# A change to a kernel

A Trainium2 kernel in raw Bass. Each change is traced through the code before it is run; then its result is given, and at the end why.

## The inputs

From the reference program:

~~~python
D_MODEL = 1024
BATCH = 1
SEQ = 256
DEPTH = 2
DEC_BATCH = 8
DEC_SEQ = 4
PAST_LEN = 2048
PAGE_SIZE = 128
N_GDN_HEADS = 4
GDN_HEAD_DIM = 128
GDN_WIDTH = N_GDN_HEADS * GDN_HEAD_DIM
GDN_CONV_WIDTH = 4
GDN_CHUNK = 64
CONF_WIDTH = D_MODEL - GDN_WIDTH
CONF_GROUPS = 4
CONF_KERNEL = 31
D_FF_DENSE = 2816
N_EXPERTS = 8
TOP_K = 2
D_FF_EXPERT = 3584
MOE_BLOCK = 128
N_DENSE_LAYERS = (DEPTH + 1) // 2
N_MOE_LAYERS = DEPTH // 2
N_MOD = 6
RMS_EPS = 1e-6
LN_EPS = 1e-5
QKV_WIDTH = 3 * GDN_WIDTH
IN_WIDTH = QKV_WIDTH + GDN_WIDTH + 2 * N_GDN_HEADS + 2 * CONF_WIDTH
kernel_name = "hybrid_gdn_conformer_adaln_moe_step"
~~~

The reference program's inputs, by name, type and shape:

~~~text
x_prompt: float32 [1, 256, 1024]
x_sample: float32 [8, 4, 1024]
c_prompt: float32 [1, 1024]
c_sample: float32 [8, 1024]
state_gdn: float32 [2, 8, 4, 128, 128]
state_gdn_conv: float32 [2, 8, 3, 1536]
state_conf_conv: float32 [2, 8, 30, 512]
w_ada: float32 [2, 1024, 6144]
b_ada: float32 [2, 6144]
g_norm1: float32 [2, 1024]
g_norm2: float32 [2, 1024]
w_in: float32 [2, 1024, 3080]
w_gdn_conv: float32 [2, 4, 1536]
a_log: float32 [2, 4]
dt_bias: float32 [2, 4]
g_gdn_out: float32 [2, 128]
w_conf_dw: float32 [2, 31, 512]
b_conf_dw: float32 [2, 512]
g_conf_ln: float32 [2, 512]
b_conf_ln: float32 [2, 512]
w_out: float32 [2, 1024, 1024]
w_ff_gate: float32 [1, 1024, 2816]
w_ff_up: float32 [1, 1024, 2816]
w_ff_down: float32 [1, 2816, 1024]
w_router: float32 [1, 1024, 8]
b_router: float32 [1, 8]
w_exp_gate: float32 [1, 8, 1024, 3584]
w_exp_up: float32 [1, 8, 1024, 3584]
w_exp_down: float32 [1, 8, 3584, 1024]
g_final: float32 [1024]
~~~

## The kernel

This version passes the check below. Parts that the changes do not touch are left out, as marked.

~~~python
from contextlib import ExitStack
import numpy as np
import concourse.bass as bass
from concourse import mybir
F32 = mybir.dt.float32
F32R = mybir.dt.float32r
I32 = mybir.dt.int32
ACT = mybir.ActivationFunctionType
ALU = mybir.AluOpType
AX = mybir.AxisListType
P = 128
D = 1024
KD = D // P
DEPTH = 2
TP, NB, TD = 256, 8, 4
TS = NB * TD
T = TP + TS
NC_ = 1 + NB
H = 4
# ... lines 20 to 22 left out
CT = 4
MODS = 6
FT = 2816 // P
NE = 8
FC = 3584 // 512
# ... lines 28 to 32 left out
UNIT = 2048
NRAW, NSPLIT, LEAD = 6, 3, 2
N_ADA, N_IN, N_OUT, N_UP, N_DOWN = 24, 12, 4, FT, FT * KD // 16
# ... lines 36 to 38 left out
ADA_HEAD = [(0, m) for m in range(M_FIRST)]
_rest = [(0, m) for m in range(M_FIRST, M_ADA)] + [(1, m) for m in range(M_FIRST)]
ADA_BEHIND = [dict(zip(range(N_IN), _rest)),
              dict(zip((0, 1, 3, 4, 6, 7, 9, 10), [(1, m) for m in range(M_FIRST, M_ADA)]))]
SEQUENCE = [("ada", l, 2 * m + half) for l, m in ADA_HEAD for half in range(2)]
for _l in range(DEPTH):
    for _i in range(N_IN):
        SEQUENCE.append(("in", _l, _i))
        if _i in ADA_BEHIND[_l]:
            SEQUENCE += [("ada", ADA_BEHIND[_l][_i][0], 2 * ADA_BEHIND[_l][_i][1] + half) for half in range(2)]
    SEQUENCE += [("out", _l, _i) for _i in range(N_OUT)]
    if _l == 0:
        SEQUENCE += [("up", 0, _i) for _i in range(N_UP)] + [("down", 0, _i) for _i in range(N_DOWN)]
PLACE = {key: u for u, key in enumerate(SEQUENCE)}
# ... lines 53 to 63 stand in the diff
def in_unit(l, i):
    return PLACE["in", l, i]
def ada_unit_of(l, v):
    return PLACE["ada", l, v]
# ... lines 68 to 70 left out
_conf = [[COL_U + c * P, COL_G + c * P] for c in range(CT)]
IN_COLS = _conf[0] + _conf[1] + [m * P for m in range(QKV_T)] + [COL_Z + h * P for h in range(H)] + _conf[2] + _conf[3]
CONV_POOL = 2 * H
COLUMNS_IN = 316
def taps_in(l, i):
    done = sum(taps_in(l, j) for j in range(i)) if i else 0
    want = ((8, 3) if l == 0 else (10, 5))[I_QKV + H + 1 <= i < I_QKV + H + 1 + H] if i else 0
    return min(want, 2 * CK - done)
# ... lines 79 to 140 left out
class Steps:
    def __init__(self, eng, sem, at=0, extra=None):
        self.eng, self.sem, self.n, self.extra = eng, sem, at, extra
    def __call__(self, instruction):
        self.n += 1
        instruction.then_inc(self.sem, 1)
        self.eng.wait_ge(self.sem, self.n if self.extra is None else self.extra + self.n)
def later(value, it=None, per=0):
    return value if it is None else it * per + value
def program(nc, units, x_in, c_in, par_in, const_in, gdn_in, qst_in, cst_in,
            y_out, gdnp_out, gdns_out, qst_out, cst_out):
    ctx = ExitStack()
    with ctx:
        base = (nc.sbuf_base + 63) // 64 * 64
        room = nc.sbuf_usable_end - base - 64
        ctx.enter_context(nc.sbuf_tensor("arena", [P, room // 4], F32))
# ... lines 157 to 164 left out
        raw = [keep(f"raw{i}", UNIT) for i in range(NRAW)]
        whi = [keep(f"whi{i}", UNIT, F32R) for i in range(NSPLIT)]
        wlo = [keep(f"wlo{i}", UNIT, F32R) for i in range(NSPLIT)]
# ... lines 168 to 189 left out
        yc = at("yc", r0 + 55296, CT * T)
        qpad = at("qpad", r0 + 59904, QKV_T * QPAD)
        cpad = at("cpad", r0 + 75040, CT * CPAD)
        oall = at("oall", r0 + 84480, H * T)
# ... lines 194 to 225 left out
        ps = ctx.enter_context(nc.psum_tensor("ps", [P, 8, 512], F32))
# ... lines 227 to 237 left out
        def pc(name, lo=0, n=None):
            a, b = PCOL[name]
            return par[:, a + lo:(b if n is None else a + lo + n)]
        def cc(name, rows=P, cols=None):
            a, b = CCOL[name]
            return con[0:rows, a:(b if cols is None else a + cols)]
        def kt(t, n=KD):
            return t[:, :].rearrange("p (k t) -> p k t", k=n)
        x3, hi3, lo3, hf3, sq3 = kt(x), kt(h_hi), kt(h_lo), kt(hf), kt(sq)
        qp3, cp3 = kt(qpad, QKV_T), kt(cpad, CT)
# ... lines 248 to 250 left out
            return m9[:, :, 1:NC_].unsqueeze(3).to_broadcast([P, m9.shape[1], NB, TD])
        mod3 = [m[:, :].rearrange("p (s k c) -> p s k c", s=MODS, k=KD) for m in mod]
        gain3 = [g[:, :].rearrange("p (k c) -> p k c", k=KD) for g in gain]
        sem = lambda name: ctx.enter_context(nc.semaphore(name))
# ... lines 255 to 261 stand in the diff
        tap_prompt, taps_ready, taps_summed = sem("tap_prompt"), sem("taps_ready"), sem("taps_summed")
        dve_step, act_step = sem("dve_step"), sem("act_step")
        cs_ready, cstat_ready, expa_ready = sem("cs_ready"), sem("cstat_ready"), sem("expa_ready")
        row_ready, modT_ready, mod_ready = sem("row_ready"), sem("modT_ready"), sem("mod_ready")
        x_ready, sq_ready, ss_ready, rstd_ready = sem("x_ready"), sem("sq_ready"), sem("ss_ready"), sem("rstd_ready")
        hf_ready, hhi_ready, hlo_ready = sem("hf_ready"), sem("hhi_ready"), sem("hlo_ready")
        pad_ready, ab_done, ab_copied, conv_done = sem("pad_ready"), sem("ab_done"), sem("ab_copied"), sem("conv_done")
        silu_done = sem("silu_done")
        pool_step, pconv_done, psilu_done = sem("pool_step"), sem("pconv_done"), sem("psilu_done")
        qsq_ready, qss_ready, qrs_ready, qn_ready = sem("qsq_ready"), sem("qss_ready"), sem("qrs_ready"), sem("qn_ready")
        cmean_done, cent_ready, csq_ready, css_ready = sem("cmean_done"), sem("cent_ready"), sem("csq_ready"), sem("css_ready")
        crs_ready, cn_ready, cy_ready = sem("crs_ready"), sem("cn_ready"), sem("cy_ready")
        beta_ready, abs_ready, sp_ready, g_ready = sem("beta_ready"), sem("abs_ready"), sem("sp_ready"), sem("g_ready")
        cum_ready, eg_ready, beg_ready = sem("cum_ready"), sem("eg_ready"), sem("beg_ready")
        gb_ready, mm1_done, er_ready, diff_ready, dexp_ready, dmask_ready = (
            sem(n) for n in ("gb_ready", "mm1_done", "er_ready", "diff_ready", "dexp_ready", "dmask_ready"))
        A_ready, qk_ready, at_done, at_copied, linit_ready = (
            sem(n) for n in ("A_ready", "qk_ready", "at_done", "at_copied", "linit_ready"))
        mt_ready, pm_done, pm_copied, q_done, l_ready = (
            sem(n) for n in ("mt_ready", "pm_done", "pm_copied", "q_done", "l_ready"))
        kv_done, kv_ready, w_done, nw_ready, qd_ready = (
            sem(n) for n in ("kv_done", "kv_ready", "w_done", "nw_ready", "qd_ready"))
        vn_done, vn_ready, o_done, o_copied, s_done, s_ready = (
# ... lines 285 to 292 stand in the diff
        tokT_done, tok_hi_ready, tok_lo_ready, lg_done, lsub_ready, lexp_ready = (
            sem(n) for n in ("tokT_done", "tok_hi_ready", "tok_lo_ready", "lg_done", "lsub_ready", "lexp_ready"))
        sel_ready, pos_done, npass_ready, posT_done, posT_ready = (
            sem(n) for n in ("sel_ready", "pos_done", "npass_ready", "posT_done", "posT_ready"))
        psel_ready, gx_done, gx_copied, gt_done, gw_done, hthi_ready, htlo_ready, ptsel_ready = (
            sem(n) for n in ("psel_ready", "gx_done", "gx_copied", "gt_done", "gw_done", "hthi_ready", "htlo_ready", "ptsel_ready"))
        eg_gate, eg_prod, eT_done, eahi_ready, ealo_ready = (
            sem(n) for n in ("eg_gate", "eg_prod", "eT_done", "eahi_ready", "ealo_ready"))
        yhi_ready, ylo_ready, scat_done, facc_added, pass_step = (
# ... lines 302 to 326 stand in the diff
        block = ctx.enter_context(nc.Block())
        @block.sync
        def _(sp):
            sp.dma_start(cs[:, :], c_in).then_inc(c_loaded, 16)
            def load(u, index, it=None, per=0, first=False):
                at_ = sp.snap(index * (P * UNIT)) if it is not None else index * (P * UNIT)
# ... lines 333 to 338 stand in the diff
                sp.dma_start(raw[u % NRAW][:, :], src).then_inc(raw_in[u % NRAW], 16)
            flat = units.rearrange("u p n -> (u p n)")
            for u in range(NRAW):
                load(u, u, first=True)
                if u == 1:
                    sp.dma_start(con[:, :], const_in).then_inc(con_loaded, 16)
                    sp.dma_start(x[:, :], x_in).then_inc(x_loaded, 16)
                if u == 3:
                    sp.dma_start(par[:, :], par_in).then_inc(par_loaded, 16)
            for u in range(NRAW, U_MOE + NRAW):
                load(u, u)
            sp.wait_ge(npass_ready, 1)
            n_pass = sp.value_load(npass_i[0:1, 0:1], min_val=1, max_val=3)
            with sp.Fori(0, n_pass) as p_:
                with sp.Fori(0, NE) as e_:
                    for k in range(PER_EXPERT):
                        load(U_MOE + NRAW + k, e_ * PER_EXPERT + (U_MOE + NRAW + k), p_ * NE + e_, PER_EXPERT)
            def landed(u):
                return sp.snap(n_pass * (NE * PER_EXPERT // NRAW * 16) + 16 * (u // NRAW + 1))
            sp.wait_ge(raw_in[U_MOE % NRAW], landed(U_MOE))
            sp.wait_ge(y_ready, 1)
            sp.dma_start(y_out[:, 0:KD * T // 2], hf[:, 0:KD * T // 2]).then_inc(y_sent, 16)
            last = landed(U_MOE + 1)
            assert U_MOE % NRAW == NRAW - 1
            for u in range(U_MOE + 1, U_MOE + NRAW):
                sp.wait_ge(raw_in[u % NRAW], last)
            sp.dma_start(y_out[:, KD * T // 2:], hf[:, KD * T // 2:]).then_inc(y_sent, 16)
            sp.wait_ge(y_sent, 32)
        @block.gpsimd
        def _(pool):
# ... lines 369 to 400 left out
            for l in range(DEPTH):
# ... lines 402 to 407 left out
                pool.dma_start(cp3[:, :, CSAMP:CPAD], cst_in[l].rearrange("p (m s) -> p m s", m=CT)).then_inc(pads_in, 16)
# ... lines 409 to 411 left out
                if l:
                    pool.wait_ge(o_ready, l)
                for c in range(CT):
                    bank, use, _ = tiles[(("in", l), CONF_UNITS[c], 0)]
                    pool.wait_ge(bank_free[bank], use + 1)
                    if c or l:
                        pool.wait_ge(taps_summed, CT * l + c)
# ... lines 419 to 449 left out
            pool.wait_ge(st_out, 64 * DEPTH)
# ... lines 451 to 458 left out
            pool.wait_ge(p_out, 16 * DEPTH)
        @block.scalar
        def _(act):
            step = Steps(act, act_step)
            def split_hi(s, it=None, per=0):
                u = unit_of(s)
                act.wait_ge(raw_in[u % NRAW], later(16 * (u // NRAW + 1), it, per // NRAW * 16))
                if s >= NSPLIT:
                    act.wait_ge(unit_used, later(s - NSPLIT + 1, it, per))
                act.activation(whi[s % NSPLIT][:, :], raw[u % NRAW][:, :], ACT.Copy).then_inc(hi_split, 1)
# ... lines 469 to 472 left out
            def wait_tile(key, it=None, per=0):
# ... lines 474 to 476 left out
            def row_copy(l, m, place, bank):
                n = ADA_AT[ada_unit_of(l, 2 * m + 1)]
                act.wait_ge(ada_used, n + 1)
                act.activation(modrow[place][n // 2 % 3][:, :], ps[:, bank, :], ACT.Copy).then_inc(row_ready, 1)
            def rsqrt(out, in_, scale, eps, done):
                step(act.activation(out, in_, ACT.Ln, bias=cc(eps), scale=scale))
                act.activation(out, out, ACT.Exp, scale=-0.5).then_inc(done, 1)
# ... lines 484 to 493 left out
            def round_h(n):
                for half in range(2):
                    ks = slice(4 * half, 4 * half + 4)
                    act.wait_ge(hf_ready, 2 * n + half + 1)
                    act.activation(hi3[:, ks], hf3[:, ks], ACT.Copy).then_inc(hhi_ready, 1)
            def silu_tile(l, m):
                if m < CONV_POOL:
                    act.wait_ge(pconv_done, CONV_POOL * l + m + 1)
                    src, done = pconv[m % 2], psilu_done
                else:
                    act.wait_ge(conv_done, H * l + m - CONV_POOL + 1)
                    src, done = ctmp[:, (m % 2) * COLUMNS_IN:(m % 2 + 1) * COLUMNS_IN], silu_done
                act.activation(kt(qkv, QKV_T)[:, m, 0:TP], src[:, 0:TP], ACT.Silu)
                act.activation(seqs(kt(qkv, QKV_T)[:, m]),
                               src[:, QSAMP:QSAMP + NB * QSEG].rearrange("p (b s) -> p b s", s=QSEG)[:, :, 0:TD],
                               ACT.Silu).then_inc(done, 1)
            def project_in(l):
                for i in range(N_IN):
                    if i - 1 in ADA_BEHIND[l]:
                        row_copy(*ADA_BEHIND[l][i - 1], 1, 5 + (i - 1) % 2)
                    if i in CONF_UNITS:
                        c = CONF_UNITS.index(i)
                        bank = wait_tile((("in", l), i, 1))
                        if c:
                            ub, uu, _ = tiles[(("in", l), CONF_UNITS[c - 1], 0)]
                            act.wait_ge(bank_free[ub], uu + 1)
                        act.activation(sg[:, 0:T], ps[:, bank, 0:T], ACT.Sigmoid).then_inc(bank_free[bank], 1)
                    elif i < I_Z:
                        if i == I_QKV:
                            act.wait_ge(pads_in, 32 * (l + 1))
                        for s in range(2):
                            m = 2 * (i - I_QKV) + s
                            bank = wait_tile((("in", l), i, s))
                            act.activation(qp3[:, m, CW - 1:QSAMP], ps[:, bank, 0:TP], ACT.Copy)
                            act.activation(qp3[:, m, QSAMP:QPAD].rearrange("p (b s) -> p b s", s=QSEG)[:, :, CW - 1:QSEG],
                                           seqs(ps[:, bank]), ACT.Copy).then_inc(bank_free[bank], 1)
                    else:
                        for s in range(2):
                            bank = wait_tile((("in", l), i, s))
                            act.activation(kt(zs, H)[:, 2 * (i - I_Z) + s], ps[:, bank, 0:T], ACT.Silu)\
                                .then_inc(bank_free[bank], 1)
                    if i >= 4:
# ... lines 536 to 542 stand in the diff
                src = gg[0:n, blk_i * H:(blk_i + 1) * H].unsqueeze(2).to_broadcast([n, H, P])
                act.activation(heads(blk[b]["MT"], n, P), src, ACT.Copy).then_inc(gb_ready, 1)
            def block_start(l, b, blk_i, n):
                act.wait_ge(mm1_done, 3 * l + blk_i + 1)
# ... lines 547 to 552 left out
            def copy_at(l, b, blk_i, n):
                act.wait_ge(at_done, 3 * l + blk_i + 1)
                act.activation(heads(blk[b]["AT"], n, n), bank_heads(b, n, n), ACT.Copy).then_inc(at_copied, 1)
            def copy_pm(l, b, n, q):
                act.wait_ge(pm_done, 13 * l + q + 1)
                act.activation(heads(blk[b]["PM"], n, n), bank_heads(2 + b, n, n), ACT.Copy).then_inc(pm_copied, 1)
            def scale_kv(l, b, blk_i, n, kd, first):
                act.wait_ge(kv_done, 3 * l + blk_i + 1)
                for bank, dst, scale in ((first, blk[b]["da"], bEG), (b, kd, cut(small, 84, 12)), (2 + b, blk[b]["AT"], beta)):
                    for h in range(H):
                        c = blk_i * H + h
                        last = act.activation(heads(dst, n, P)[:, h], bank_heads(bank, n, P)[:, h], ACT.Copy,
                                              scale=scale[0:n, c:c + 1])
                last.then_inc(kv_ready, 1)
            def negate_w(l, b, blk_i, n):
                act.wait_ge(w_done, 2 * l + blk_i + 1)
                act.activation(heads(blk[b]["PM"], P, n), bank_heads(4 + b, P, n), ACT.Copy, scale=-1.0)\
                    .then_inc(nw_ready, 1)
            def copy_vn(l, b, blk_i, n, dst, bank):
                act.wait_ge(vn_done, 3 * l + blk_i + 1)
                act.activation(heads(dst, n, P), bank_heads(bank, n, P), ACT.Copy).then_inc(vn_ready, 1)
# ... lines 574 to 586 left out
            def square_out(l, blk_i, cols):
                act.wait_ge(o_copied, 3 * l + blk_i + 1)
                act.activation(kt(osq, H)[:, :, cols], kt(oall, H)[:, :, cols], ACT.Square).then_inc(osq_ready, 1)
            def mixer(l):
# ... lines 591 to 630 left out
                for s in range(2):
                    act.activation(swq[:, s * H * TS:(s + 1) * H * TS].rearrange("p (n t) -> p n t", t=TD),
                                   ps[:, 4, 0:2 * H * TS].rearrange("p (n s t) -> p n s t", s=2, t=TD)[:, :, s],
                                   ACT.Copy).then_inc(swq_copied, 1)
# ... lines 635 to 641 left out
                act.wait_ge(oss_ready, 2 * l + 1)
# ... lines 643 to 645 left out
                act.activation(kt(ors, H)[:, :, 0:TP], kt(ors, H)[:, :, 0:TP], ACT.Exp, scale=-0.5).then_inc(ors_ready, 1)
                scale_kv(l, 0, 2, TS, blk[1]["MT"], 4)
                act.wait_ge(cn_ready, 2 * l + 2)
                for c in range(CT):
                    last = act.activation(kt(yc, CT)[:, c], kt(yc, CT)[:, c], ACT.Silu, bias=pc(f"bln{l}", c, 1),
# ... lines 651 to 664 stand in the diff
                           cs[:, :].rearrange("p (k c) -> p k c", k=KD), ACT.Silu).then_inc(cstat_ready, 1)
            squares(0)
            row_copy(*ADA_HEAD[0], 0, 4)
            row_copy(*ADA_HEAD[1], 0, 5)
# ... lines 669 to 671 left out
            for l in range(DEPTH):
                a, _ = PCOL[f"alog{l}"]
                act.activation(par[:, a:a + 12], par[:, a:a + 12], ACT.Exp).then_inc(expa_ready, 1)
            row_copy(*ADA_HEAD[2], 0, 6)
            split_hi(0)
            row_copy(*ADA_HEAD[3], 0, 4)
            round_h(0)
# ... lines 679 to 686 stand in the diff
                split_hi(S_UP + i + LEAD, it, 6)
                bank, use, (s, v) = tiles[("up", i, 0)]
                act.wait_ge(s, later(v, it, 6))
                ub, uu, _ = tiles[("up", i, 1)]
# ... lines 691 to 693 left out
                dst = act_hi[:, i * T:(i + 1) * T] if it is None else act_hi[:, bass.ds(it * (6 * T) + i * T, T)]
                act.activation(dst, ctmp[:, (i % 2) * 316:(i % 2) * 316 + T], ACT.Copy).then_inc(ahi_ready, 1)
# ... lines 696 to 700 left out
                up(c)
            for i in range(N_DOWN):
                split_hi(S_DOWN + i + LEAD)
            norm(2)
# ... lines 705 to 712 stand in the diff
            act.activation(ex, lg, ACT.Exp).then_inc(lexp_ready, 1)
            for b in range(3):
                n = TS if b == 2 else P
                if b == 2:
                    act.wait_ge(pad_ready, DEPTH + 1)
                act.wait_ge(tokT_done, b + 1)
                act.activation(tok_hi[0:n, b * D:(b + 1) * D].rearrange("p (a n) -> p a n", a=2),
                               ps[0:n, 2 * b:2 * b + 2, :], ACT.Copy).then_inc(tok_hi_ready, 1)
            act.wait_ge(npass_ready, 1)
            n_pass = act.value_load(npass_i[0:1, 0:1], min_val=1, max_val=3)
            def gather(g, q, part, bank=7):
                if part < 2:
                    act.wait_ge(gx_done, g * 2 + part + 1)
                    act.activation(xe[:, part * 512:(part + 1) * 512], ps[:, bank, :], ACT.Copy).then_inc(gx_copied, 1)
                elif part < 4:
                    act.wait_ge(gt_done, g * 2 + part - 1)
                    act.activation(ht_hi[q][:, (part - 2) * 512:(part - 1) * 512], ps[:, bank, :], ACT.Copy).then_inc(hthi_ready, 1)
            with act.Fori(0, n_pass) as p_:
                for part in range(4):
                    gather(p_ * (NE + 1), 0, part, part)
                with act.Fori(0, NE // 2) as pair:
                    for q in range(2):
                        it = p_ * NE + pair * 2 + q
                        def round_hidden(c):
                            act.wait_ge(eT_done, it * FC + c + 1)
                            act.activation(at_hi[:, :], ps[:, 4, :], ACT.Copy).then_inc(eahi_ready, 1)
                        for k, (kind, c, half) in enumerate(expert_units()):
                            split_hi(S_MOE + k + LEAD, it, PER_EXPERT)
                            if kind == "g" and half:
                                act.wait_ge(unit_used, later(S_MOE + k + 1, it, PER_EXPERT))
# ... lines 743 to 752 left out
                        act.wait_ge(unit_used, later(S_MOE + PER_EXPERT, it, PER_EXPERT))
# ... lines 754 to 757 left out
        def _(dve):
            step = Steps(dve, dve_step)
            def split_lo(s, it=None, per=0):
                dve.wait_ge(hi_split, later(s + 1, it, per))
                dve.tensor_tensor(wlo[s % NSPLIT][:, :], raw[unit_of(s) % NRAW][:, :], whi[s % NSPLIT][:, :].bitcast(F32),
                                  ALU.subtract).then_inc(lo_split, 1)
# ... lines 764 to 767 left out
            def wait_tile(key, it=None, per=0):
# ... lines 769 to 783 left out
            def norm(n):
# ... lines 785 to 802 left out
                for half in range(2):
                    ks = slice(4 * half, 4 * half + 4)
                    dve.wait_ge(hhi_ready, 2 * n + half + 1)
                    dve.tensor_tensor(lo3[:, ks], hf3[:, ks], hi3[:, ks].bitcast(F32), ALU.subtract).then_inc(hlo_ready, 1)
            def conf_taps(l, first, end):
                for n in range(first, end):
# ... lines 809 to 817 left out
                    dve.wait_ge(tap_prompt, l * CT * CK + n)
                    dve.scalar_tensor_tensor(y, cp3[:, c, j:j + TP], w, y, ALU.mult, ALU.add).then_inc(tap_prompt, 1)
            def sample_taps(l, c):
                dve.wait_ge(taps_ready, CT * l + c + 1)
# ... lines 822 to 838 left out
            def fill(l, n):
                n = min(n, CT * CK - taps[0])
                conf_taps(l, taps[0], taps[0] + n)
                taps[0] += n
            def project_in(l):
                taps[0] = 0
                for i in range(N_IN):
# ... lines 846 to 854 left out
                    if i in CONF_UNITS:
                        c = CONF_UNITS.index(i)
                        bank = wait_tile((("in", l), i, 0))
                        gb, gu, _ = tiles[(("in", l), i, 1)]
                        dve.wait_ge(bank_free[gb], gu + 1)
# ... lines 860 to 866 stand in the diff
                dve.tensor_copy(ab[:, 0:16], ps[:, 4, 0:16])
                dve.tensor_copy(ab[0:TS, 16:24], ps[0:TS, 4, 16:24]).then_inc(ab_copied, 1)
            def decay_rates(l):
                dve.wait_ge(ab_copied, l + 1)
# ... lines 871 to 881 left out
            def differences(l, b, blk_i, n):
                dve.wait_ge(er_ready, 3 * l + blk_i + 1)
                for dst, clip in (("da", ALU.max), ("dq", ALU.min)):
                    for h in range(H):
                        last = dve.tensor_scalar(heads(blk[b][dst], n, n)[:, h], bank_heads(b, n, n)[:, h],
                                                 gcs[0:n, blk_i * H + h:blk_i * H + h + 1], 0.0, ALU.subtract, clip)
# ... lines 888 to 897 left out
            def inverse_start(l, b, blk_i, n):
# ... lines 899 to 905 left out
                dve.tensor_tensor(LT, wide("ident"), LT, ALU.subtract).then_inc(linit_ready, 1)
            def inverse_level(l, b, n, q, s, final):
# ... lines 908 to 916 left out
                dve.tensor_tensor(half(LT, 1), half(LT, 1), half(ps[0:n, 6 + b, 0:H * n], 1), ALU.subtract).then_inc(l_ready, 1)
# ... lines 918 to 930 left out
            def center_conf(l, t):
                y = kt(yc, CT)[:, 2 * t:2 * t + 2]
                dve.wait_ge(cmean_done, 2 * l + t + 1)
                dve.wait_ge(taps_summed, CT * (l + 1))
                dve.wait_ge(tap_prompt, CT * CK * (l + 1))
                dve.scalar_tensor_tensor(y, ps[:, 0:2, 0:T], -1.0 / P, y, ALU.mult, ALU.add).then_inc(cent_ready, 1)
            def scale_conf(l, t):
                y = kt(yc, CT)[:, 2 * t:2 * t + 2]
                dve.wait_ge(crs_ready, 2 * l + t + 1)
                dve.tensor_tensor(y, y, kt(crs, CT)[:, 2 * t:2 * t + 2], ALU.mult).then_inc(cn_ready, 1)
            def gate_out(l, r, cols):
                o3 = kt(oall, H)[:, :, cols]
                dve.wait_ge(ors_ready, 2 * l + r + 1)
                step(dve.tensor_tensor(o3, o3, kt(ors, H)[:, :, cols], ALU.mult))
                last = dve.scalar_tensor_tensor(o3, o3, pc(f"gout{l}"), kt(zs, H)[:, :, cols], ALU.mult, ALU.mult)
                if r:
                    last.then_inc(o_ready, 1)
            def mixer(l):
# ... lines 949 to 984 left out
                for s, first in enumerate((H, 0)):
                    last = dve.tensor_copy(wq5[:, :, :, s], kt(qkv, QKV_T)[:, first:first + H, TP:T]
# ... lines 987 to 1006 left out
                dve.tensor_tensor(own, own, blk[0]["da"][0:TS, :], ALU.subtract).then_inc(rest_ready, 1)
                gate_out(l, 0, slice(0, TP))
                spread(l, 0)
                dve.wait_ge(o_done, 3 * l + 3)
                dve.wait_ge(qd_ready, 3 * l + 3)
# ... lines 1012 to 1022 stand in the diff
                    dve.wait_ge(sst_done, H * l + h)
                v = heads(blk[1]["er"], TS, P)[:, h].unsqueeze(1).to_broadcast([TS, NB, P])
                dve.tensor_tensor(vx[0:TS, :].rearrange("p (b n) -> p b n", b=NB), v,
                                  cc("seqp", TS).unsqueeze(2).to_broadcast([TS, NB, P]), ALU.mult).then_inc(vx_ready, 1)
# ... lines 1027 to 1034 left out
            def residual(key, l, which, d):
                bank, use, (s, v) = tiles[key]
                dve.wait_ge(s, v)
                add_gated(ps[:, bank], mod3[l][:, which], d, bank_free[bank])
            def add_gated(src, gate, d, read):
# ... lines 1040 to 1043 left out
                if read is not None:
# ... lines 1045 to 1051 left out
            split_lo(0)
            modulation(0, 0)
            norm(0)
            split_lo(1)
            project_in(0)
            modulation(0, 1)
            modulation(1, 0)
# ... lines 1059 to 1070 stand in the diff
                split_lo(S_UP + i + LEAD, it, 6)
                gb, gu, _ = tiles[("up", i, 0)]
                bank, use, (s, v) = tiles[("up", i, 1)]
                dve.wait_ge(bank_free[gb], later(gu + 1, it, 3))
# ... lines 1075 to 1079 left out
                cols = slice(i * T, (i + 1) * T) if it is None else bass.ds(it * (6 * T) + i * T, T)
                dve.tensor_tensor(act_lo[:, cols], tmp, act_hi[:, cols].bitcast(F32), ALU.subtract).then_inc(alo_ready, 1)
# ... lines 1082 to 1088 left out
            for i in range(N_DOWN):
                split_lo(S_DOWN + i + LEAD)
# ... lines 1091 to 1108 left out
            dve.tensor_tensor(g3(lg), g3(lg), wide(m1), ALU.subtract).then_inc(lsub_ready, 1)
# ... lines 1110 to 1129 left out
            for b in range(3):
                n = TS if b == 2 else P
                dve.wait_ge(tok_hi_ready, b + 1)
                if b == 2:
                    dve.wait_ge(pad_ready, DEPTH + 1)
                dve.tensor_tensor(tok_lo[0:n, b * D:(b + 1) * D].rearrange("p (a n) -> p a n", a=2),
                                  ps[0:n, 2 * b:2 * b + 2, :],
                                  tok_hi[0:n, b * D:(b + 1) * D].bitcast(F32).rearrange("p (a n) -> p a n", a=2),
                                  ALU.subtract).then_inc(tok_lo_ready, 1)
# ... lines 1139 to 1149 left out
            dve.wait_ge(pad_ready, DEPTH + 2)
# ... lines 1151 to 1174 left out
            with dve.Fori(0, n_pass) as p_:
# ... lines 1176 to 1178 left out
                with dve.Fori(0, NE // 2) as pair:
                    for q in range(2):
# ... lines 1181 to 1186 left out
                        for k, (kind, c, half) in enumerate(expert_units()):
# ... lines 1188 to 1190 left out
                            if kind == "u" and half:
                                dve.wait_ge(eg_gate, it * FC + c + 1)
                                dve.wait_ge(unit_used, later(S_MOE + k + 1, it, PER_EXPERT))
# ... lines 1194 to 1205 left out
                        dve.scalar_tensor_tensor(ye_lo[:, :].rearrange("p (a n) -> p a n", a=2), ps[:, 5:7, :], pslot[q],
                                                 ye_hi[:, :].bitcast(F32).rearrange("p (a n) -> p a n", a=2),
                                                 ALU.mult, ALU.subtract).then_inc(ylo_ready, 1)
# ... lines 1209 to 1222 left out
        def _(pe):
            mm = pe.matmul
# ... lines 1225 to 1228 left out
            def three(out, w_hi, w_lo, x_hi, x_lo, start, stop):
                mm(out, w_hi, x_hi, start=start, stop=False)
                mm(out, w_hi, x_lo, start=False, stop=False)
                return mm(out, w_lo, x_hi, start=False, stop=stop)
            def ada_pair(l, m, bank):
                cst3 = cstat[:, :].rearrange("p (k c) -> p k c", k=KD)
                for half in range(2):
                    u = ada_unit_of(l, 2 * m + half)
                    pe.wait_ge(raw_in[u % NRAW], 16 * (u // NRAW + 1))
# ... lines 1238 to 1240 left out
                    last.then_inc(ada_used, 1)
# ... lines 1242 to 1248 left out
            def sums(src3, n, banks, done):
                for i in range(n):
                    last = mm(ps[:, banks[i], 0:src3.shape[2]], cc("ones"), src3[:, i], start=True, stop=True)
                last.then_inc(done, 1)
# ... lines 1253 to 1261 left out
            def pair(phase, i, u, ready=None, it=None):
                pe.wait_ge(lo_split, later(u + 1, it, 6))
                for s in range(2):
# ... lines 1265 to 1273 left out
                    last.then_inc(unit_used if s else tile_done, 1)
# ... lines 1275 to 1339 left out
            def mixer(l):
# ... lines 1341 to 1359 left out
                for i in range(len(LEVELS)):
# ... lines 1361 to 1364 left out
                    if i in (2, 4):
                        pe.wait_ge(taps_summed, CT * (l + 1))
                        pe.wait_ge(tap_prompt, CT * CK * (l + 1))
# ... lines 1368 to 1378 left out
                for b in range(2):
# ... lines 1380 to 1398 left out
                    for h in range(H):
                        last = mm(bank_heads(2 + b, P, P)[:, h], heads(blk[b]["L"], P, P)[:, h], heads(blk[b]["MT"], P, P)[:, h],
# ... lines 1401 to 1408 left out
                pe.wait_ge(osq_ready, 2 * l + 1)
                sums(kt(osq, H)[:, :, 0:TP], H, range(1, 8, 2), oss_ready)
# ... lines 1411 to 1416 left out
                for h in range(H):
                    last = mm(bank_heads(2, n, P)[:, h], heads(blk[0]["LT"], n, n)[:, h], heads(blk[0]["AT"], n, P)[:, h],
# ... lines 1419 to 1421 left out
                for h in range(H):
                    last = mm(bank_heads(0, P, n)[:, h], heads(blk[1]["er"], n, P)[:, h], heads(blk[0]["dq"], n, n)[:, h],
                              start=True, stop=True)
                last.then_inc(o_done, 1)
                pe.wait_ge(osq_ready, 2 * l + 2)
# ... lines 1427 to 1449 stand in the diff
                    for half in range(2):
                        last = mm(ps[:, 4 + 2 * (i % 2) + half, :], heads(blk[1]["MT"], TS, P)[:, i],
                                  vx[0:TS, half * 512:(half + 1) * 512], start=True, stop=True)
                    last.then_inc(sst_done, 1)
# ... lines 1454 to 1463 left out
            def token_rates(l):
                pe.wait_ge(hf_ready, 4 * l + 2)
                a, _ = PCOL[f"wab{l}"]
                for b in range(3):
                    n = TS if b == 2 else P
                    for k in range(KD):
                        last = mm(ps[0:n, 4, 8 * b:8 * b + 8], hf3[:, k, b * P:b * P + n], par[:, a + 8 * k:a + 8 * k + 8],
                                  start=(k == 0), stop=(k == KD - 1))
                last.then_inc(ab_done, 1)
            def project_in(l):
                for i in range(N_IN):
                    pair(("in", l), i, S_IN[l] + i, (hlo_ready, 4 * l + 1))
# ... lines 1476 to 1496 left out
            for n in range(FT * KD):
# ... lines 1498 to 1500 left out
                if n % 16 == 0:
                    pe.wait_ge(lo_split, u + 1)
# ... lines 1503 to 1508 left out
                if n % 16 == 15:
                    last.then_inc(unit_used, 1)
                elif f == FT - 1:
                    last.then_inc(tile_done, 1)
# ... lines 1513 to 1548 left out
            def gather(g, e, part, bank=7):
# ... lines 1550 to 1567 left out
                else:
# ... lines 1569 to 1571 left out
                    mm(ps[:, 7, 8:8 + T], cc("ones", NE), pos_e[0:NE, :], start=True, stop=True).then_inc(gw_done, 1)
            def scatter(d, q, bank):
                w = slice(d * P, (d + 1) * P)
                mm(ps[:, bank, 0:T], ye_hi[:, w], pt_sel[q][:, :], start=True, stop=False)
                mm(ps[:, bank, 0:T], ye_lo[:, w], pt_sel[q][:, :], start=False, stop=True).then_inc(scat_done, 1)
            with pe.Fori(0, n_pass) as p_:
                for part in range(5):
                    gather(p_ * (NE + 1), 0, part, part if part < 4 else 7)
                with pe.Fori(0, NE // 2) as pair:
                    for q in range(2):
# ... lines 1582 to 1589 left out
                        for k, (kind, c, half) in enumerate(expert_units()):
# ... lines 1591 to 1595 left out
                            pe.wait_ge(lo_split, later(u + 1, it, PER_EXPERT))
                            if kind == "d":
                                if half == 0:
                                    pe.wait_ge(ealo_ready, it * FC + c + 1)
                                bank, a_hi, a_lo, first, end = 5 + half, at_hi, at_lo, c == 0, c == FC - 1
                                off = 0
                            else:
                                if c >= 2 and half == 0:
                                    pe.wait_ge(eg_gate if kind == "g" else eg_prod, it * FC + c - 1)
                                bank, first, end = (0 if kind == "g" else 2) + c % 2, half == 0, half == 1
# ... lines 1606 to 1612 left out
                            last.then_inc(unit_used, 1)
# ... lines 1614 to 1728 left out
~~~

## The check

Each version is built for the chip and then run in the instruction-level simulator with its race detector on. The run must end, and the outputs must be finite and agree with the reference within bounds. A version can fail by a data race, a semaphore race, a deadlock, NaN or inf, wrong values, a read of memory that it has not written, or a refusal by the build. The simulator fills memory that was never written with NaN and refuses most reads of bytes that still belong to an earlier tile.

## Change 1, to the kernel above

~~~diff
--- before.py
+++ after.py
@@ -53,11 +53,13 @@
 U_OUT = [PLACE["out", l, 0] for l in range(DEPTH)]
 U_UP, U_DOWN, U_MOE = PLACE["up", 0, 0], PLACE["down", 0, 0], len(SEQUENCE)
 N_UNITS = U_MOE + NE * PER_EXPERT
-SPLIT_UNITS = [u for u, key in enumerate(SEQUENCE) if key[0] != "ada"]
+SPLIT_UNITS = [u for u, key in enumerate(SEQUENCE) if key[0] not in ("ada", "out")]
 SPLIT_AT = {u: s for s, u in enumerate(SPLIT_UNITS)}
 ADA_AT = {u: n for n, u in enumerate(u for u, key in enumerate(SEQUENCE) if key[0] == "ada")}
-S_OUT, S_IN = [SPLIT_AT[u] for u in U_OUT], [SPLIT_AT[PLACE["in", l, 0]] for l in range(DEPTH)]
+OUT_AT = {U_OUT[l] + i: N_OUT * l + i for l in range(DEPTH) for i in range(N_OUT)}
+S_IN = [SPLIT_AT[PLACE["in", l, 0]] for l in range(DEPTH)]
 S_UP, S_DOWN, S_MOE = SPLIT_AT[U_UP], SPLIT_AT[U_DOWN], len(SPLIT_UNITS)
+S_AFTER = [S_UP, S_MOE]
 MOE_SHIFT = U_MOE - S_MOE
 def unit_of(s):
     return SPLIT_UNITS[s] if s < S_MOE else s + MOE_SHIFT
@@ -255,7 +257,7 @@
         raw_in = [sem(f"raw_in{i}") for i in range(NRAW)]
         hi_split = sem("hi_split")
         lo_split = sem("lo_split")
-        unit_used, ada_used = sem("unit_used"), sem("ada_used")
+        unit_used, ada_used, out_used = sem("unit_used"), sem("ada_used"), sem("out_used")
         tile_done = sem("tile_done")
         bank_free = [sem(f"bank_free{i}") for i in range(4)]
         con_loaded, par_loaded, x_loaded, c_loaded = sem("con_loaded"), sem("par_loaded"), sem("x_loaded"), sem("c_loaded")
@@ -285,8 +287,8 @@
             sem(n) for n in ("vn_done", "vn_ready", "o_done", "o_copied", "s_done", "s_ready"))
         wq_ready, rest_ready, swq_done, swq_copied, vx_ready, sst_in, sst_done, sst_ready = (
             sem(n) for n in ("wq_ready", "rest_ready", "swq_done", "swq_copied", "vx_ready", "sst_in", "sst_done", "sst_ready"))
-        osq_ready, oss_ready, ors_ready, o_ready, mhi_ready, mlo_ready = (
-            sem(n) for n in ("osq_ready", "oss_ready", "ors_ready", "o_ready", "mhi_ready", "mlo_ready"))
+        osq_ready, oss_ready, ors_ready, o_ready = (
+            sem(n) for n in ("osq_ready", "oss_ready", "ors_ready", "o_ready"))
         ahi_ready, alo_ready = sem("ahi_ready"), sem("alo_ready")
         pads_in, pads_out, st_out, p_out, y_ready, y_sent = (
             sem(n) for n in ("pads_in", "pads_out", "st_out", "p_out", "y_ready", "y_sent"))
@@ -302,25 +304,25 @@
             sem(n) for n in ("yhi_ready", "ylo_ready", "scat_done", "facc_added", "pass_step"))
         tiles = {}
         uses, done = [0] * 4, [0]
-        def place(key, bank, unit=None):
+        def place(key, bank, unit=None, used=None):
             if unit is None:
                 done[0] += 1
-            tiles[key] = (bank, uses[bank], (tile_done, done[0]) if unit is None else (unit_used, unit + 1))
+            tiles[key] = (bank, uses[bank], (tile_done, done[0]) if unit is None else (used or unit_used, unit + 1))
             uses[bank] += 1
-        def place_pairs(phase, first, n):
+        def place_pairs(phase, first, n, used=None):
             for i in range(n):
                 place((phase, i, 0), 2 * (i % 2))
-                place((phase, i, 1), 2 * (i % 2) + 1, first + i)
+                place((phase, i, 1), 2 * (i % 2) + 1, first + i, used)
         def place_down():
             for d in range(KD):
                 end = FT * (d + 1)
                 place(("down", d), d % 4, S_DOWN + end // 16 - 1 if end % 16 == 0 else None)
         place_pairs(("in", 0), S_IN[0], N_IN)
-        place_pairs(("out", 0), S_OUT[0], N_OUT)
+        place_pairs(("out", 0), N_OUT * 0, N_OUT, out_used)
         place_pairs("up", S_UP, N_UP)
         place_down()
         place_pairs(("in", 1), S_IN[1], N_IN)
-        place_pairs(("out", 1), S_OUT[1], N_OUT)
+        place_pairs(("out", 1), N_OUT * 1, N_OUT, out_used)
         first = len(ADA_HEAD) + len(ADA_BEHIND[0])
         PAIRS_DONE = {(0, 0): len(ADA_HEAD), (0, 1): first, (1, 0): first, (1, 1): 2 * M_ADA}
         uses_at = {l: [tiles[(("in", l), N_IN - 2 + b // 2, b % 2)][1] + 1 for b in range(4)] for l in range(DEPTH)}
@@ -333,6 +335,8 @@
                 before = u - NRAW
                 if not first and before in ADA_AT:
                     sp.wait_ge(ada_used, ADA_AT[before] + 1)
+                elif not first and before in OUT_AT:
+                    sp.wait_ge(out_used, OUT_AT[before] + 1)
                 elif not first:
                     sp.wait_ge(lo_split, later(SPLIT_AT[before] + 1 if before < U_MOE else before - MOE_SHIFT + 1, it, per))
                 src = flat[bass.ds(at_, P * UNIT)].rearrange("(p n) -> p n", p=P)
@@ -536,7 +540,8 @@
                         silu_tile(l, i - 4)
                     if i >= 8:
                         silu_tile(l, CONV_POOL + i - 8)
-                    split_hi(S_IN[l] + i + LEAD)
+                    if i + LEAD < N_IN:
+                        split_hi(S_IN[l] + i + LEAD)
                 if N_IN - 1 in ADA_BEHIND[l]:
                     row_copy(*ADA_BEHIND[l][N_IN - 1], 1, 5 + (N_IN - 1) % 2)
             def gate_rows(l, b, blk_i, n):
@@ -651,14 +656,10 @@
                                           scale=pc(f"gln{l}", c, 1))
                 last.then_inc(cy_ready, 1)
                 act.preload_act_table_set(LOG_EXP)
-                act.wait_ge(cy_ready, l + 1)
                 copy_vn(l, 0, 2, TS, blk[1]["er"], 2)
-                act.activation(hi3[:, 4:8], kt(yc, CT), ACT.Copy).then_inc(mhi_ready, 1)
                 square_out(l, 2, slice(TP, T))
                 act.wait_ge(oss_ready, 2 * l + 2)
                 rsqrt(kt(ors, H)[:, :, TP:T], ps[:, 0:8:2, 0:TS], 1.0 / P, "eps6", ors_ready)
-                act.wait_ge(o_ready, l + 1)
-                act.activation(hi3[:, 0:4], kt(oall, H), ACT.Copy).then_inc(mhi_ready, 1)
             act.wait_ge(c_loaded, 16)
             act.wait_ge(cs_ready, 1)
             act.activation(cstat[:, :].rearrange("p (k c) -> p k c", k=KD)[:, :, 0:NC_],
@@ -679,8 +680,8 @@
             split_hi(1)
             project_in(0)
             mixer(0)
-            for i in range(N_OUT):
-                split_hi(S_OUT[0] + i + LEAD)
+            for s in range(LEAD):
+                split_hi(S_AFTER[0] + s)
             norm(1)
             round_h(1)
             def up(i, it=None):
@@ -705,8 +706,8 @@
             round_h(2)
             project_in(1)
             mixer(1)
-            for i in range(N_OUT):
-                split_hi(S_OUT[1] + i + LEAD)
+            for s in range(LEAD):
+                split_hi(S_AFTER[1] + s)
             norm(3)
             round_h(3)
             act.wait_ge(lsub_ready, 1)
@@ -860,7 +861,8 @@
                         dve.tensor_tensor(cp3[:, c, CK - 1:CSAMP], ps[:, bank, 0:TP], sg[:, 0:TP], ALU.mult)
                         dst = cp3[:, c, CSAMP:CPAD].rearrange("p (b s) -> p b s", s=CSEG)[:, :, CK - 1:CSEG]
                         dve.tensor_tensor(dst, seqs(ps[:, bank]), seqs(sg), ALU.mult).then_inc(bank_free[bank], 1)
-                    split_lo(S_IN[l] + i + LEAD)
+                    if i + LEAD < N_IN:
+                        split_lo(S_IN[l] + i + LEAD)
             def copy_rates(l):
                 step(dve.memset(ab, 0.0))
                 dve.wait_ge(ab_done, l + 1)
@@ -1012,11 +1014,7 @@
                 dve.tensor_tensor(kt(oall, H)[:, :, TP:T], bank_heads(0, P, TS),
                                   swq[:, H * TS:2 * H * TS].rearrange("p (h n) -> p h n", h=H), ALU.add)\
                     .then_inc(o_copied, 1)
-                dve.wait_ge(mhi_ready, 2 * l + 1)
-                dve.tensor_tensor(lo3[:, 4:8], kt(yc, CT), hi3[:, 4:8].bitcast(F32), ALU.subtract).then_inc(mlo_ready, 1)
                 gate_out(l, 1, slice(TP, T))
-                dve.wait_ge(mhi_ready, 2 * l + 2)
-                dve.tensor_tensor(lo3[:, 0:4], kt(oall, H), hi3[:, 0:4].bitcast(F32), ALU.subtract).then_inc(mlo_ready, 1)
             def spread(l, h):
                 dve.wait_ge(vn_ready, 3 * l + 3)
                 if h:
@@ -1059,12 +1057,13 @@
             mixer(0)
             def project_out(l):
                 for i in range(N_OUT):
-                    split_lo(S_OUT[l] + i + LEAD)
                     for s in range(2):
                         residual((("out", l), i, s), l, 2, 2 * i + s)
                     new_states(l, i)
                     if i + 1 < H:
                         spread(l, i + 1)
+                    if i < LEAD:
+                        split_lo(S_AFTER[l] + i)
             project_out(0)
             norm(1)
             def up(i, it=None):
@@ -1427,23 +1426,22 @@
                 sums(kt(osq, H)[:, :, TP:T], H, range(0, 8, 2), oss_ready)
                 pe.wait_ge(ors_ready, 2 * l + 2)
             def project_out(l):
+                parts = [kt(oall, H)[:, k] for k in range(H)] + [kt(yc, CT)[:, c] for c in range(CT)]
                 for i in range(N_OUT):
-                    u = S_OUT[l] + i
-                    pe.wait_ge(lo_split, u + 1)
-                    parts = [(0, 4), (1, 4), (0, 0), (1, 0)] if i == 0 else [(0, 4), (0, 0), (1, 4), (1, 0)]
-                    for s, first in parts:
+                    u = U_OUT[l] + i
+                    pe.wait_ge(raw_in[u % NRAW], 16 * (u // NRAW + 1))
+                    for s, first in [(0, 4), (1, 4), (0, 0), (1, 0)] if i == 0 else [(0, 4), (0, 0), (1, 4), (1, 0)]:
                         bank, use, _ = tiles[(("out", l), i, s)]
                         if first:
-                            pe.wait_ge(mlo_ready, 2 * l + 1)
+                            pe.wait_ge(cy_ready, l + 1)
                             pe.wait_ge(bank_free[bank], use)
                         else:
-                            pe.wait_ge(mlo_ready, 2 * l + 2)
+                            pe.wait_ge(o_ready, l + 1)
                         for k in range(first, first + 4):
                             w = slice((s * KD + k) * P, (s * KD + k + 1) * P)
-                            last = three(ps[:, bank, 0:T], whi[u % NSPLIT][:, w], wlo[u % NSPLIT][:, w], hi3[:, k], lo3[:, k],
-                                         k == 4, k == 3)
+                            last = mm(ps[:, bank, 0:T], raw[u % NRAW][:, w], parts[k], start=(k == 4), stop=(k == 3))
                         if not first:
-                            last.then_inc(unit_used if s else tile_done, 1)
+                            last.then_inc(out_used if s else tile_done, 1)
                     pe.wait_ge(vx_ready, H * l + i + 1)
                     if i >= 2:
                         pe.wait_ge(sst_ready, H * l + i - 1)
~~~

### Trace

1. Hunks in order.
- Constants: "out" units leave `SPLIT_UNITS`; `OUT_AT` and `S_AFTER` appear; `S_OUT` goes.
- Semaphores: `out_used` is added; `mhi_ready` and `mlo_ready` go.
- `place`/`place_pairs`: the s=1 tile of an out unit is keyed to `out_used`.
- `load`: reuse of a raw slot after an out unit waits on `out_used`.
- ACT: `split_hi` is guarded by `i + LEAD < N_IN`; the two `hi3` copies and their waits go; two splits follow each mixer.
- DVE: `split_lo` gets the same guard; the `lo3` subtracts go; the four splits in `project_out` become two.
- PE: `project_out` multiplies `raw` with `oall`/`yc`, one matmul per k.

2. Numbering. The in, out, up, down phases have 12, 4, 22, 11 units. Split units were 12+4+22+11+12+4 = 65 and are now 57. Now `S_IN[0]`=0, `S_UP`=12, `S_DOWN`=34, `S_IN[1]`=45, `S_MOE`=57. The ada units number 48, so `U_MOE` = 48+65 = 113 and 113 % 6 = 5, matching the unchanged assert. `MOE_SHIFT` = 56, so `unit_of(57)` = 113. `before - MOE_SHIFT + 1` for before=113 gives 58, the `lo_split` count after s=57. These agree.

3. Is every split issued once and in order? Layer 0: 0 and 1 up front, then i=0..9 issue 2..11; i=10 and 11 are skipped. After the mixer ACT issues 12 and 13. `up(i)` issues 14..35, and down i=0..10 issues 36..46. These last two are `S_IN[1]` and its successor. Layer 1 i=0..9 issues 47..56, then `S_AFTER[1]` issues 57 and 58, and MoE k=0 issues 59. DVE issues the same list: i=0,1 in `project_out` give 12 and 13. The guarded placement keeps `hi_split`/`lo_split` counts equal to s+1.

4. Are whi/wlo slots safe? For s=12 ACT waits `unit_used` >= 10, so unit 9, in the same slot 0, is consumed. For s=13 it waits 11. For s=57 it waits 55. Out units no longer increment `unit_used`: `last.then_inc(out_used if s else tile_done, 1)`. The count therefore matches s. DVE writes wlo after `hi_split`, hence after that wait.

5. Raw slots. Layer 0's tail is in11, ada, ada, out0..3, up0. Load of up0 has before = ada, and up1 has before = ada. Load of up2 has before = out0 and waits `out_used` >= 1. Up5 waits 4. Layer 1's tail is ada, ada, in11, out0..3: MoE unit 113 has before = ada, 114 has in11, 115 has out0 and waits 5. MoE 118 has out3 and waits 8. The dynamic loads start at `U_MOE + NRAW`, so before >= 113 and the new branch is not taken there. PE increments `out_used` on the final s=1 matmul. For i=0 the order ends (0,0),(1,0); for i>0 it ends (1,4),(1,0). In both, s=0 reads are already issued, and the Trainium skill's TensorE page states that matmuls start and complete in program order. The slot is not released early.

6. Can `raw_in` be met by another increment? PE waits `16 * (u // NRAW + 1)`. The next load of that slot is issued only after `out_used` for this unit, which follows the PE wait. One increment is in flight per slot, so the wait is unambiguous.

7. Deadlock? ACT reaches split 12 after the mixer, needing only up0's load, which step 5 shows depends on ada use and earlier splits. In layer 1, splits 57 and 58 need loads whose predecessors are ada and in11; neither needs an out unit. DVE at i=0 runs `residual` 0 and 1, `new_states`, `spread(l, 1)`, then waits for ACT. PE at i=1 needs vx from that spread, which precedes the DVE wait. PE at i=2 needs `sst_ready` from `new_states(l, 0)`, also earlier. ACT does not wait for the new DVE splits before issuing both, so no ring forms.

8. Are the new reads complete? For `yc`, `cy_ready` rises on the last Silu, and PE waits `cy_ready` >= l+1 before k=4..7. For `oall`, `o_ready` rises on the r=1 gate. The r=0 gate on columns 0:TP is earlier on the same VectorE queue, which is a strict FIFO in the skill. PE waits `o_ready` >= l+1 before k=0..3. Both names are written whole before the read: the r=0 and r=1 gates cover 0:TP and TP:T.

9. Are `parts` and the weights matched? The old hi3[0:4] came from `oall` and hi3[4:8] from `yc`; the new list has `oall` at 0..3 and `yc` at 4..7. The slice `(s * KD + k) * P` is unchanged and spans 16·128 = 2048 = `UNIT`. Both operands are fp32 in SBUF; the moving width is T=288, 1152 bytes in one 2 KiB bank. `sums` already mixes fp32 constants and data in the same way. Start is k==4 and stop k==3, and the two groups open at i=0 are in banks 0 and 1, so a start flag does not clear the other's bits. Full fp32 replaces a three-product approximation, so values should not worsen.

10. Is PSUM free for PE at i=0? PE still waits `ors_ready` >= 2l+2, and ACT reads banks 0:8:2 for it. The DVE read of bank 0 ends in `o_copied`, which `square_out` waits before `osq_ready`, and PE waits that. ACT's bank 2 read by `copy_vn` comes before that square on ACT. The removed `mlo_ready` wait was not the sole guard. `bank_free` counts are unchanged: DVE residuals still release.

11. `yc` and `oall` now live longer, through all of `project_out`. Who overwrites them? Pool in layer 1 waits `bank_free` of an in tile, which follows PE's out matmuls. DVE taps depend on cpad from the same tiles. `act_hi` is written after up tiles; hf in `norm` needs the whole x, hence all residuals. Pool after the layer loop waits `st_out` 64*DEPTH, whose last states come from sst matmuls issued after the last out matmul. The scratch of `add_gated` and the destinations of `new_states` may be written while out2/out3 still read. Their addresses are in lines left out, so an alias cannot be shown or excluded.

12. Side effects of removed waits. At i=10,11 DVE used to wait for ACT after all `silu_tile` calls. Its later conv buffer reuse is guarded in lines left out; `silu_done` exists for it. The DVE reads after the mixer's removed `mhi_ready` waits have their own: `spread` waits `vn_ready`, `gate_out` waits `ors_ready`. ACT's lost `o_ready` wait is followed by splits into whi, guarded by `unit_used`. Readers of hi3/lo3 in `project_out` are gone, so the next `round_h` no longer has those reads to respect.

13. `used or unit_used` takes `out_used` for out tiles if a semaphore handle is truthy; for `up` it is None. Value N_OUT*l+i+1 equals `OUT_AT`+1, so `residual` waits 1..8.

14. Weighing: no fault is shown in the printed lines. The riskiest new access is PE's direct read of `oall` and `raw`, closed by `pe.wait_ge(o_ready, l + 1)` and by the `out_used` wait in `load`. The remaining risk is an unseen alias over `yc`/`oall` or a lost transitive order, either of which would be a data race. The forecast is a pass.

Verdict before the run: it passes the check (chance of passing: 77 in 100).

### Result

The version passed the check. It also gave the right result on a Trainium2 chip.

## Why change 1 passed

A near version deadlocked:

~~~text
DeadlockException: Deadlock detected!
simulate(): machine quiescent with 47 timeline(s) still parked — deadlock:
  core 0 I-1490: parked on SemWait { wait: SyncWait { sync_type: semaphore, id: 100, ant_name: Some("raw_in0"), wait_mode: sem_ge_imm, wait_value: Some(144), wait_reg: None }, receive_overhead_ns: 4 }
  core 0 I-253: parked on SemWait { wait: SyncWait { sync_type: semaphore, id: 109, ant_name: Some("ada_used"), wait_mode: sem_ge_imm, wait_value: Some(31), wait_reg: None }, receive_overhead_ns: 0 }
[cut]
~~~

From that version to this one:

~~~diff
--- before.py
+++ after.py
@@ -60,4 +60,5 @@
 S_IN = [SPLIT_AT[PLACE["in", l, 0]] for l in range(DEPTH)]
 S_UP, S_DOWN, S_MOE = SPLIT_AT[U_UP], SPLIT_AT[U_DOWN], len(SPLIT_UNITS)
+S_AFTER = [S_UP, S_MOE]
 MOE_SHIFT = U_MOE - S_MOE
 def unit_of(s):
@@ -540,5 +541,6 @@
                     if i >= 8:
                         silu_tile(l, CONV_POOL + i - 8)
-                    split_hi(S_IN[l] + i + LEAD)
+                    if i + LEAD < N_IN:
+                        split_hi(S_IN[l] + i + LEAD)
                 if N_IN - 1 in ADA_BEHIND[l]:
                     row_copy(*ADA_BEHIND[l][N_IN - 1], 1, 5 + (N_IN - 1) % 2)
@@ -679,4 +681,6 @@
             project_in(0)
             mixer(0)
+            for s in range(LEAD):
+                split_hi(S_AFTER[0] + s)
             norm(1)
             round_h(1)
@@ -703,4 +707,6 @@
             project_in(1)
             mixer(1)
+            for s in range(LEAD):
+                split_hi(S_AFTER[1] + s)
             norm(3)
             round_h(3)
@@ -856,5 +862,6 @@
                         dst = cp3[:, c, CSAMP:CPAD].rearrange("p (b s) -> p b s", s=CSEG)[:, :, CK - 1:CSEG]
                         dve.tensor_tensor(dst, seqs(ps[:, bank]), seqs(sg), ALU.mult).then_inc(bank_free[bank], 1)
-                    split_lo(S_IN[l] + i + LEAD)
+                    if i + LEAD < N_IN:
+                        split_lo(S_IN[l] + i + LEAD)
             def copy_rates(l):
                 step(dve.memset(ab, 0.0))
@@ -1056,4 +1063,6 @@
                     if i + 1 < H:
                         spread(l, i + 1)
+                    if i < LEAD:
+                        split_lo(S_AFTER[l] + i)
             project_out(0)
             norm(1)
~~~

The easiest break was removing the "out" units from the split stream while keeping a look-ahead of `LEAD` = 2. Split 12 is now up0, load unit 48, raw slot 0. ACT waits for `raw_in0` >= 16 * (48 // 6 + 1) = 144. SP loads unit 48 only after unit 42, the first ada unit behind in11, is used: `ADA_AT` = 30, so `ada_used` >= 31. Both values stand in the near version's message.

That version called `split_hi(S_IN[l] + i + LEAD)` at i = 10 too. ACT would then park on up0 before trip 11, which holds `row_copy` for the pair behind in10, the in11 sigmoid and the last `silu_tile` calls. SP waited for PE to use unit 42. The closing link, PE waiting behind ACT's remaining work, is likely; those PE lines are left out and the cut message does not name it.

The guard `if i + LEAD < N_IN:` stops the early call, and `split_hi(S_AFTER[0] + s)` makes it after `mixer(0)`. DVE has the same guard, with splits 12 and 13 moved into `project_out`. The older kernel was protected because split 12 was out0, unit 44, whose slot predecessor is in10, unit 38. The rule comes from the code: an in-order engine may not wait for a load whose slot is released only by work behind that engine's later instructions.

The trace in hindsight. The forecast was right. Step 7 decided it, with steps 3 and 5: split 12 comes after the mixer, and up0's load depends on ada use.

Step 12 is false in "At i=10,11 DVE used to wait for ACT after all `silu_tile` calls". At i=10 ACT had issued tiles 6 and 10, while 7 and 11 came at i=11. The other unit, slot and semaphore numbers recount correctly.

Steps 11 and 12 rested partly on left-out lines. The pass settles, for the simulator, the doubts about aliases of `yc`/`oall` and lost transitive orders. The chip run shows only a right result there. Step 13's condition on a truthy handle is settled too.

To carry over. When units leave a prefetch stream but keep their load slots, recompute which unit each look-ahead split now names, then trace its slot's release back through every engine to see that it does not need work queued behind that split.
